# A change to a kernel

A Trainium2 kernel in raw Bass. Each change is traced through the code before it is run; then its result is given, and at the end why.

## The inputs

From the reference program:

~~~python
D_MODEL = 1024
BATCH = 1
SEQ = 256
DEPTH = 1
N_META = 16
EPS = 1e-6
MLA_HEADS = 8
Q_LORA = 384
KV_LORA = 256
QK_NOPE = 64
QK_ROPE = 32
V_DIM = 64
ROPE_BASE = 10000.0
Q_BLOCK = 128
LRU_WIDTH = D_MODEL
LRU_BLOCKS = 8
LRU_BW = LRU_WIDTH // LRU_BLOCKS
CONV_WIDTH = 4
LRU_C = 8.0
N_EXPERTS = 32
TOP_K = 4
D_FF = D_MODEL
SWIGLU_ALPHA = 1.702
SWIGLU_LIMIT = 7.0
EXPERT_BLOCK = 128
OFF_CQ = 0
OFF_CKV = OFF_CQ + Q_LORA
OFF_KR = OFF_CKV + KV_LORA
OFF_RX = OFF_KR + QK_ROPE
OFF_RG = OFF_RX + LRU_WIDTH
OFF_GATE = OFF_RG + LRU_WIDTH
D_IN = OFF_GATE + 2 * D_MODEL
kernel_name = 'hybrid_mla_rglru_moe_meta'
_drawn_inputs = setup_inputs
def setup_inputs(seed: int = 0) -> dict:
    key = jax.random.key(seed)
    ks = jax.random.split(key, 32)
    f32 = jnp.float32
    def nrm(k, shape, scale):
        return jax.random.normal(k, shape, f32) * scale
    def gain(k, shape):
        return 1.0 + 0.01 * jax.random.normal(k, shape, f32)
    L = DEPTH
    a0 = jax.random.uniform(ks[13], (L, LRU_WIDTH), f32, 0.9, 0.999)
    return {
        'x': nrm(ks[0], (BATCH, SEQ, D_MODEL), 1.0),
        'meta_tokens': nrm(ks[1], (N_META, D_MODEL), 1.0),
        'norm_mix_g': gain(ks[2], (L, D_MODEL)),
        'w_in': nrm(ks[3], (L, D_MODEL, D_IN), D_MODEL ** -0.5),
        'b_gate': nrm(ks[4], (L, 2 * D_MODEL), 0.02),
        'q_norm_g': gain(ks[5], (L, Q_LORA)),
        'w_uq': nrm(ks[6], (L, Q_LORA, MLA_HEADS * (QK_NOPE + QK_ROPE)), Q_LORA ** -0.5),
        'kv_norm_g': gain(ks[7], (L, KV_LORA)),
        'w_ukv': nrm(ks[8], (L, KV_LORA, MLA_HEADS * (QK_NOPE + V_DIM)), KV_LORA ** -0.5),
        'w_ao': nrm(ks[9], (L, MLA_HEADS * V_DIM, D_MODEL), (MLA_HEADS * V_DIM) ** -0.5),
        'conv_w': nrm(ks[10], (L, CONV_WIDTH, LRU_WIDTH), CONV_WIDTH ** -0.5),
        'conv_b': nrm(ks[11], (L, LRU_WIDTH), 0.02),
        'w_rg_a': nrm(ks[12], (L, LRU_BLOCKS, LRU_BW, LRU_BW), LRU_BW ** -0.5),
        'b_rg_a': nrm(ks[14], (L, LRU_WIDTH), 0.02),
        'w_rg_x': nrm(ks[15], (L, LRU_BLOCKS, LRU_BW, LRU_BW), LRU_BW ** -0.5),
        'b_rg_x': nrm(ks[16], (L, LRU_WIDTH), 0.02),
        'rg_lambda': jnp.log(a0) - jnp.log1p(-a0),
        'w_ro': nrm(ks[17], (L, LRU_WIDTH, D_MODEL), LRU_WIDTH ** -0.5),
        'w_out': nrm(ks[18], (L, D_MODEL, D_MODEL), D_MODEL ** -0.5),
        'norm_ffn_g': gain(ks[19], (L, D_MODEL)),
        'w_router': nrm(ks[20], (L, D_MODEL, N_EXPERTS), D_MODEL ** -0.5),
        'b_router': nrm(ks[21], (L, N_EXPERTS), 0.01),
        'w_up': nrm(ks[22], (L, N_EXPERTS, D_MODEL, 2 * D_FF), D_MODEL ** -0.5),
        'b_up': nrm(ks[23], (L, N_EXPERTS, 2 * D_FF), 0.02),
        'w_down': nrm(ks[24], (L, N_EXPERTS, D_FF, D_MODEL), D_FF ** -0.5),
        'b_down': nrm(ks[25], (L, N_EXPERTS, D_MODEL), 0.02),
        'norm_final_g': gain(ks[26], (D_MODEL,)),
    }
def setup_inputs(seed=0):
    import zlib
    import numpy as np
    out = dict(_drawn_inputs(seed))
    spreads = {}
    factors = {'b_gate': 3.245,
     'q_norm_g': 4.503,
     'kv_norm_g': 3.686,
     'b_rg_a': 33.802,
     'b_rg_x': 13.977,
     'b_up': 5.218,
     'b_down': 20.99,
     'norm_final_g': 176.431,
     'conv_b': 3.084,
     'norm_ffn_g': 3.097,
     'b_router': 4.33}
    for name, (base, spread) in spreads.items():
        noise = np.random.default_rng([zlib.crc32(name.encode()), seed]).standard_normal(out[name].shape)
        drawn = base * np.exp(spread * noise) if base else spread * noise
        out[name] = __import__('jax').numpy.asarray(drawn.astype(out[name].dtype))
    for name, factor in factors.items():
        out[name] = (out[name] * factor).astype(out[name].dtype)
    return out
~~~

## The kernel

This version passes the check below. Parts that the changes do not touch are left out, as marked.

~~~python
import math
from contextlib import ExitStack
import numpy as np
import concourse.bass as bass
from concourse import mybir
F32 = mybir.dt.float32
I32 = mybir.dt.int32
ALU = mybir.AluOpType
ACT = mybir.ActivationFunctionType
AX_X = mybir.AxisListType.X
P = 128
D = 1024
N_META = 16
SEQ = 256
T = SEQ + N_META
# ... lines 16 to 18 left out
NOPE, ROPE, VD = 64, 32, 64
QD = NOPE + ROPE
# ... lines 21 to 23 left out
E = 32
TOP_K = 4
F = 1024
# ... lines 27 to 33 left out
KT = D // P
QT = Q_LORA // P
KVT = KV_LORA // P
TT = SEQ // P
# ... lines 38 to 42 left out
CAP = 64
BLOCKS = SEQ // CAP
UNROLL = 4
GROUPS = E // UNROLL
# ... lines 47 to 49 left out
NCOL = E * BLOCKS + UNROLL
# ... lines 51 to 58 left out
CA = {}
_n = 0
for _name, _w in (("ident", 128), ("ones", 128), ("mask", 272), ("rot", 32), ("cos", T), ("sin", T)):
# ... lines 62 to 64 left out
CB = {}
_n = 0
for _name, _w in (("upper", 128), ("slot_id", 128), ("pick", NCOL), ("block_base", NCOL)):
    CB[_name] = (_n, _n + _w)
    _n += _w
NCB = _n
def constants():
    a = np.zeros((P, NCA), np.float32)
    a[:, slice(*CA["ident"])] = np.eye(P, dtype=np.float32)
    a[:, slice(*CA["ones"])] = 1.0
    q, k = np.arange(P)[:, None], np.arange(P)[None, :]
    a[:, CA["mask"][0] + 144:CA["mask"][1]] = np.where(k <= q, 0.0, MASKED)
    half = ROPE // 2
    rot = np.zeros((ROPE, ROPE), np.float32)
# ... lines 79 to 81 left out
    a[NOPE:QD, slice(*CA["rot"])] = rot
    inv = (np.float32(ROPE_BASE) ** (-np.arange(0, ROPE, 2, dtype=np.float32) / np.float32(ROPE))).astype(np.float32)
    ang = np.arange(T, dtype=np.float32)[:, None] * inv[None, :]
    a[NOPE:QD, slice(*CA["cos"])] = np.tile(np.cos(ang).astype(np.float32).T, (2, 1))
    a[NOPE:QD, slice(*CA["sin"])] = np.tile(np.sin(ang).astype(np.float32).T, (2, 1))
    b = np.zeros((P, NCB), np.float32)
# ... lines 88 to 94 stand in the diff
    loads = [("in", 0, 256), ("in", 256, 256), ("in", 512, 160), ("in", OFF_RX, 256), ("in", OFF_RG, 256),
             ("uq", 0, 384), ("uq", 384, 384), ("ukv", 0, 1024), ("gates", 0, 2)]
    for p in range(1, 4):
        loads += [("in", OFF_RX + 256 * p, 256), ("in", OFF_RG + 256 * p, 256), ("gates", 2 * p, 2)]
    for p in range(5):
# ... lines 100 to 107 left out
def layer(nc, x_in, meta_in, vec_in, ca_in, cb_in, w_in, w_uq, w_ukv, w_ao, w_rg_a, w_rg_x, w_ro, w_out,
          norm_ffn_g, w_router, b_router, w_exp, b_up, b_down, norm_final_g, out):
    with ExitStack() as ctx:
        def sb(name, shape, dt=F32):
            return ctx.enter_context(nc.sbuf_tensor(name, shape, dt))
        def sem(name):
            return ctx.enter_context(nc.semaphore(name))
        ring = sb("ring", [P, SLOTS, SLOT])
        X = sb("X", [P, TT, D])
# ... lines 117 to 121 left out
        ps = ctx.enter_context(nc.psum_tensor("ps", [P, 8, 512], F32))
        at = [0]
        def view(n, start=None):
            a = at[0] if start is None else start
            if start is None:
                at[0] += n
            assert a + n <= WORK, (a, n)
            return work[:, a:a + n]
        xnT = view(KT * T).rearrange("p (k t) -> p k t", k=KT)
        qh = view(HEADS * SEQ).rearrange("p (h t) -> p h t", h=HEADS)
# ... lines 132 to 134 left out
        cq = view(QT * SEQ).rearrange("p (k t) -> p k t", k=QT)
        ckv_at = at[0]
        ckv = view(KVT * T).rearrange("p (k t) -> p k t", k=KVT)
        oT = view(4 * SEQ).rearrange("p (k t) -> p k t", k=4)
# ... lines 139 to 145 left out
        xg = view(2 * SEQ).rearrange("p (k t) -> p k t", k=2)
        ug = view(2 * SEQ).rearrange("p (k t) -> p k t", k=2)
        gel_at = at[0]
        gel = view(KT * SEQ).rearrange("p (k t) -> p k t", k=KT)
        PT = view(2 * 384, cq_at).rearrange("p (b k q) -> p b k q", b=2, k=3)
        S = view(2 * T, ckv_at).rearrange("p (b t) -> p b t", b=2)
        xs = view(3 * D, rg_at).rearrange("p (k d) -> p k d", k=3)
        metab = view(D, rg_at + 3 * D)
        sqq = view(QT * SEQ, rg_at + 4 * D - 768).rearrange("p (k t) -> p k t", k=QT)
        sqk = view(KVT * T, cq_at + 1312).rearrange("p (k t) -> p k t", k=KVT)
        rq = view(SEQ, rg_at + 1100)
        rk = view(T, rg_at + 1100 + SEQ)
        ropeu = view(2 * SEQ, gel_at + 6 * SEQ).rearrange("p (k t) -> p k t", k=2)
        q_at = KT * T
        vec_rows = view(P, q_at)[0:NVEC, :]
        mT = view(KT * SEQ, rg_at).rearrange("p (k t) -> p k t", k=KT)
        ta = view(4 * SEQ, rg_at + 2 * (T + 3) + 10 * T).rearrange("p (k t) -> p k t", k=4)
        at[0] = 0
        xn2 = view(TT * D).rearrange("p (i d) -> p i d", i=TT)
        gfin = view(D)
        posm = view(TT * NCOL).rearrange("p (i n) -> p i n", i=TT)
        gate = view(TT * NCOL).rearrange("p (i n) -> p i n", i=TT)
        lg = view(TT * E).rearrange("p (i e) -> p i e", i=TT)
        selm = view(TT * E).rearrange("p (i e) -> p i e", i=TT)
        tmp = view(6 * E).rearrange("p (k e) -> p k e", k=6)
        assert at[0] <= q_at + HEADS * SEQ
        at[0] = q_at + HEADS * SEQ
        gffn = view(D)
# ... lines 174 to 188 stand in the diff
        act_h = view(512)
        actT = view(512).rearrange("p (j t) -> p j t", j=4)
        y = view(512)
        assert at[0] <= gel_at
        hT_at = gel_at
        hT = view(KT * SEQ, hT_at).rearrange("p (i k t) -> p i k t", i=TT, k=KT)
        sqx = xn2
        sqf = view(TT * D, hT_at).rearrange("p (i d) -> p i d", i=TT)
        flag_i = sb("flag_i", [1, 1], I32)
        ident = ca[:, slice(*CA["ident"])]
        ones = ca[:, slice(*CA["ones"])]
        maskc = ca[:, slice(*CA["mask"])]
        rotm = ca[NOPE:QD, slice(*CA["rot"])]
        cosT = ca[NOPE:QD, slice(*CA["cos"])]
        sinT = ca[NOPE:QD, slice(*CA["sin"])]
        upper = cb[:, slice(*CB["upper"])]
        slot_id = cb[:, slice(*CB["slot_id"])]
        pick_e = cb[:, slice(*CB["pick"])]
        block_base = cb[:, slice(*CB["block_base"])]
# ... lines 208 to 236 left out
        cmax = col(2)
# ... lines 238 to 240 left out
        slot_loaded = [sem(f"slot_loaded{s}") for s in range(SLOTS)]
        weights_used = sem("weights_used")
        const_in, ident_in, vec_in_s, x_in0, x_in1 = (
            sem(n) for n in ("const_in", "ident_in", "vec_in_s", "x_in0", "x_in1"))
        meta_in_s, moe_in, bdn_in, gfin_in = (
            sem(n) for n in ("meta_in_s", "moe_in", "bdn_in", "gfin_in"))
        dve_chain = sem("dve_chain")
        vecT_done, vec_read, vec_ready, softplus_in, sp_exp = (
            sem(n) for n in ("vecT_done", "vec_read", "vec_ready", "softplus_in", "sp_exp"))
        hc_ready, ssx_set, x0_sumsq, x0_var, x0_std = (
            sem(n) for n in ("hc_ready", "ssx_set", "x0_sumsq", "x0_var", "x0_std"))
        x0s_ready, x_sumsq, x_var, x_std, rsx_ready = (
            sem(n) for n in ("x0s_ready", "x_sumsq", "x_var", "x_std", "rsx_ready"))
        x1s_ready, ms_ready, xT_done, xT_read, xT_read_dve = (
            sem(n) for n in ("x1s_ready", "ms_ready", "xT_done", "xT_read", "xT_read_dve"))
        xs_read = sem("xs_read")
        proj_done, proj_read, lora_sq, lora_sum, lora_var = (
            sem(n) for n in ("proj_done", "proj_read", "lora_sq", "lora_sum", "lora_var"))
        lora_std, lora_ready, krot_done, qrot_done, rope_ready = (
            sem(n) for n in ("lora_std", "lora_ready", "krot_done", "qrot_done", "rope_ready"))
        scores_done, scores_read, rowmax_ready, exp_done, probs_ready = (
            sem(n) for n in ("scores_done", "scores_read", "rowmax_ready", "exp_done", "probs_ready"))
        probsT_done, probsT_ready, attn_done, attn_ready = (
            sem(n) for n in ("probsT_done", "probsT_ready", "attn_done", "attn_ready"))
        conv_ready, gelu_arg, gelu_tanh, gelu_free, lru_tanh = (
            sem(n) for n in ("conv_ready", "gelu_arg", "gelu_tanh", "gelu_free", "lru_tanh"))
        lru_arg, lru_sqrt, recurrence_done = (
            sem(n) for n in ("lru_arg", "lru_sqrt", "recurrence_done"))
        branch_done, branch_read, out_done, h_half, h_sumsq = (
            sem(n) for n in ("branch_done", "branch_read", "out_done", "h_half", "h_sumsq"))
        h_var, h_std, xn2_ready = (
            sem(n) for n in ("h_var", "h_std", "xn2_ready"))
        wr_ready, hT_done, hT_ready, hT_ready2, logits_done = (
            sem(n) for n in ("wr_ready", "hT_done", "hT_ready", "hT_ready2", "logits_done"))
        mask_ready, gexp_done, pos_done, pos_done_read, gate_ready = (
# ... lines 276 to 283 stand in the diff
            sem(n) for n in ("lin_ready", "act_ready", "actT_done", "actT_ready", "y_ready"))
        scat_done, scat_added = (
            sem(n) for n in ("scat_done", "scat_added"))
        last_scat, last_added, f_sumsq, f_var, f_std = (
            sem(n) for n in ("last_scat", "last_added", "f_sumsq", "f_var", "f_std"))
        fin_ready, out_stored = (
            sem(n) for n in ("fin_ready", "out_stored"))
# ... lines 291 to 306 left out
        hosts = hosts[2:] + [("gr", i) for i in range(KT)]
# ... lines 308 to 314 left out
        def _(spe):
            for k in range(3):
                src = x_in[0, P * k:P * k + P, :] if k < 2 else meta_in[:, :]
                if k < 2:
                    spe.dma_start(X[:, k, :], src).then_inc((x_in0, x_in1)[k], 16)
# ... lines 320 to 322 left out
            for n, (kind, a, w) in enumerate(LOADS):
# ... lines 324 to 326 left out
                if kind == "in":
                    parts = [(KT * w, kview[:, :, a:a + w], KT)]
                elif kind == "ro":
                    parts = [(KT * w, w_ro[0].rearrange("(k p) n -> p k n", p=P)[:, :, a:a + w], KT)]
# ... lines 331 to 346 left out
            def expert_loads(it, i):
                for u in range(UNROLL):
                    for c in range(UNITS_E):
                        m = u * PER_EXPERT + SPAN * c
                        s = (M0 + m) % SLOTS
                        spe.wait_ge(weights_used, it * (UNROLL * PER_EXPERT) + (M0 + m - SLOTS + SPAN))
                        spe.dma_start(ring[:, s:s + SPAN, :].rearrange("p s n -> p (s n)"), w_exp[i * UNROLL + u, c, :, :])\
                           .then_inc(slot_loaded[s], 16)
            with spe.Fori(0, GROUPS) as it:
                expert_loads(it, it)
# ... lines 357 to 362 left out
            for i in range(TT):
                spe.wait_ge(fin_ready, i + 1)
                spe.dma_start(out[0, P * i:P * i + P, :], X[:, i, :]).then_inc(out_stored, 16)
            spe.wait_ge(out_stored, 16 * TT)
        @block.gpsimd
        def _(pool):
            pool.wait_ge(attn_ready, NU)
            pool.dma_start(gffn, norm_ffn_g[0:1, :].broadcast_to([P, D])).then_inc(moe_in, 16)
# ... lines 371 to 377 stand in the diff
            pool.wait_ge(h_half, 2 * TT)
            pool.dma_start(gfin, norm_final_g.rearrange("(a d) -> a d", a=1).broadcast_to([P, D])).then_inc(gfin_in, 16)
        @block.tensor
        def _(pe):
# ... lines 382 to 406 left out
            def project(job, c, width, lo, hi, part=0, last=False):
# ... lines 408 to 410 left out
                wv = ring[:, slot_of(n), 0:KT * w].rearrange("p (k n) -> p k n", k=KT)
                for k in range(KT):
                    ins = nc.tensor.matmul(ps[part:part + width, b, 0:hi - lo], wv[:, k, o:o + width],
                                           xnT[:, k, lo:hi], start=(k == 0), stop=(k == KT - 1))
# ... lines 415 to 421 left out
            nc.tensor.transpose(ps[:, 7, 0:NVEC], vec_rows, ident[0:NVEC, 0:NVEC]).then_inc(vecT_done, 1)
            for t in range(3):
                pe.wait_ge((x0s_ready, x1s_ready, ms_ready)[t], 1)
                for i in range(KT):
                    c = slice(P * i, P * i + P)
                    if t == 0 and i == 7:
                        pe.wait_ge(vec_read, 1)
                    if t < 2:
                        nc.tensor.transpose(ps[:, i, N_META + P * t:N_META + P * t + P], xs[:, t, c], ident)
                    else:
                        nc.tensor.transpose(ps[:, i, 0:N_META], xs[0:N_META, 2, c], ident[0:N_META, 0:N_META])\
                          .then_inc(xT_done, 1)
            pe.wait_ge(xT_read, KT // 2)
            pe.wait_ge(xT_read_dve, KT // 2)
# ... lines 436 to 582 left out
            for g in range(2):
# ... lines 584 to 589 left out
                for i in range(4):
                    b = branch_begin()
                    for k in range(4):
                        ins = nc.tensor.matmul(ps[:, b, 0:SEQ], wv[:, k, P * i:P * i + P], oT[:, k, :],
# ... lines 594 to 598 left out
            def turn_h(i):
                for k in range(KT):
                    if k % 4 == 0:
                        pe.wait_ge(h_half, 2 * i + k // 4 + 1)
                    ins = nc.tensor.transpose(ps[:, 4 + 2 * i + k // 4, P * (k % 4):P * (k % 4) + P],
                                              X[:, i, P * k:P * k + P], ident)
                    if k % 4 == 3:
                        ins.then_inc(hT_done, 1)
            def router(i):
                pe.wait_ge(hT_ready, i + 1)
                for k in range(KT):
                    if k == 4:
                        pe.wait_ge(hT_ready2, i + 1)
                    ins = nc.tensor.matmul(ps[:, i, 0:E], hT[:, i, k, :], wr[:, k, :], start=(k == 0), stop=(k == KT - 1))
# ... lines 613 to 637 left out
            router(0)
            turn_h(1)
            router(1)
            pe.wait_ge(mask_ready, 1)
            nc.tensor.matmul(ps[:, 2, 0:E], upper, selm[:, 0, :], start=True, stop=True)
# ... lines 643 to 664 stand in the diff
                    ins = nc.tensor.matmul(ps[:, 6 + c, :], gpickT[CAP * c:CAP * c + CAP, (u + 1) % 2, i, :],
                                           y[CAP * c:CAP * c + CAP, :], start=True, stop=True)
# ... lines 667 to 682 stand in the diff
                    n = it * UNROLL + u
                    w0 = u * PER_EXPERT
                    def loaded(m):
                        s = (M0 + m) % SLOTS
# ... lines 687 to 726 stand in the diff
                        wv = ring[:, s + t % SPAN, :].rearrange("p (k n) -> p k n", k=2)
                        for k in range(2):
                            f = 2 * t + k
                            g, j = f // 4, f % 4
                            for c in range(2):
                                ins = nc.tensor.matmul(ps[CAP * c:CAP * c + CAP, 5, :], actT[:, j, CAP * g:CAP * g + CAP],
# ... lines 733 to 737 left out
            with pe.Fori(0, GROUPS) as it:
                experts(it)
            with pe.If(over > 0):
                with pe.Fori(1, BLOCKS) as j:
                    with pe.Fori(0, GROUPS) as i:
                        experts(j * GROUPS + i)
                pe.wait_ge(y_ready, BLOCKS * E + 1)
                pe.wait_ge(scat_added, TT * BLOCKS * E + 1)
            pe.wait_ge(y_ready, E + 1)
# ... lines 747 to 753 stand in the diff
            act.dma_start(vec_rows, vec_in[:, :]).then_inc(vec_in_s, 16)
            act.dma_start(ca[:, 0:P], ca_in[:, 0:P]).then_inc(ident_in, 16)
            act.dma_start(ca[:, P:], ca_in[:, P:]).then_inc(const_in, 16)
            act.wait_ge(ssx_set, 1)
            nc.scalar.activation(dummy, dummy, ACT.Sqrt)
            act.wait_ge(x_in0, 16)
            nc.scalar.activation(xs[:, 0, :], X[:, 0, :], ACT.Square, accum_out=ssx[:, 0:1]).then_inc(x0_sumsq, 1)
# ... lines 761 to 763 left out
            nc.scalar.activation(xs[:, 1, :], X[:, 1, :], ACT.Square, accum_out=ssx[:, 1:2]).then_inc(x_sumsq, 1)
# ... lines 765 to 772 left out
            nc.scalar.activation(xs[0:N_META, 2, :], metab[0:N_META, :], ACT.Copy, scale=rsx[0:N_META, 2:3])\
              .then_inc(ms_ready, 1)
            act.wait_ge(vec_ready, 1)
            for i in range(0, KT, 2):
                act.wait_ge(xT_done, i + 1)
                nc.scalar.activation(xnT[:, i, :], ps[:, i, 0:T], ACT.Copy, scale=v("norm_mix_g", i)).then_inc(xT_read, 1)
            act.wait_ge(softplus_in, 1)
            nc.scalar.activation(sp[:, 0:8], sp[:, 0:8], ACT.Exp, scale=-1.0).then_inc(sp_exp, 1)
            def read(job):
# ... lines 782 to 785 left out
                if kind == "cq":
                    ins = nc.scalar.activation(cq[:, i, :], ps[:, b, 0:SEQ], ACT.Copy)
                elif kind == "ckv":
                    ins = nc.scalar.activation(ckv[:, i, :], ps[:, b, 0:T], ACT.Copy)
                elif kind == "kr":
                    ins = nc.scalar.activation(kh[NOPE:QD, 0, :], ps[NOPE:QD, b, 0:T], ACT.Copy)
                elif kind == "rx":
# ... lines 793 to 796 left out
                    ins = nc.scalar.activation(rxp[:, i % 2, CONV - 1:], ps[:, b, 0:T], ACT.Copy)
                elif kind == "q":
                    ins = nc.scalar.activation(qh[0:QD, i, :], ps[0:QD, b, 0:SEQ], ACT.Copy)
                elif kind == "k":
                    nc.scalar.activation(kh[0:NOPE, 2 * i, :], ps[0:NOPE, b, 0:T], ACT.Copy)
                    ins = nc.scalar.activation(kh[0:NOPE, 2 * i + 1, :], ps[NOPE:P, b, 0:T], ACT.Copy)
                elif kind == "v":
                    m = min(P, T - P * i)
                    ins = nc.scalar.activation(vtok[0:m, i, :], ps[0:m, b, :], ACT.Copy)
                elif kind == "rg":
                    if i >= 2:
                        act.wait_ge(gelu_free, i // 2)
                    nc.scalar.activation(ug[:, i % 2, :], ps[:, b, 0:SEQ], ACT.Square)
                    ins = nc.scalar.activation(xg[:, i % 2, :], ps[:, b, 0:SEQ], ACT.Copy)
# ... lines 811 to 826 left out
            def attention_read(s):
                if 1 <= s <= NU:
# ... lines 829 to 832 left out
                    nc.scalar.activation(PT[:, r % 2, 0:full, :],
                                         ps[:, 6, 0:P * full].rearrange("p (k q) -> p k q", k=full), ACT.Copy)
                    t, m = kts[-1]
                    nc.scalar.activation(PT[0:m, r % 2, t, :], ps[0:m, 6, P * t:P * t + P], ACT.Copy)\
                      .then_inc(probsT_ready, 1)
                if s >= 2:
# ... lines 839 to 842 left out
                    nc.scalar.activation(oT[o:o + VD, h // 2, P * b:P * b + P], ps[o:o + VD, 6, 3 * P:4 * P], ACT.Copy)\
# ... lines 844 to 886 left out
            for i in range(TT):
                act.wait_ge(h_half, 2 * i + 2)
                if i == 0:
                    nc.scalar.activation(sqx[:, i, :], X[:, i, :], ACT.Square, accum_out=ss2[:, i:i + 1])\
                      .then_inc(h_sumsq, 1)
                act.wait_ge(hT_done, 2 * i + 1)
                nc.scalar.activation(hT[:, i, 0:4, :], ps[:, 4 + 2 * i, :].rearrange("p (k t) -> p k t", k=4),
                                     ACT.Copy).then_inc(hT_ready, 1)
                if i == 1:
                    nc.scalar.activation(sqx[:, i, :], X[:, i, :], ACT.Square, accum_out=ss2[:, i:i + 1])\
                      .then_inc(h_sumsq, 1)
                act.wait_ge(h_var, i + 1)
                nc.scalar.activation(rs2[:, i:i + 1], ss2[:, i:i + 1], ACT.Sqrt).then_inc(h_std, 1)
# ... lines 900 to 907 stand in the diff
            act.wait_ge(gpickT_done, 1)
            nc.scalar.activation(gpickT[:, 0, :, :], ps[:, 5, 0:SEQ].rearrange("p (i t) -> p i t", i=TT),
                                 ACT.Copy).then_inc(gpickT_ready, 1)
# ... lines 911 to 927 stand in the diff
                experts(it)
            act.wait_ge(flag_ready, 1)
            over = act.value_load(flag_i[0:1, 0:1], min_val=0, max_val=1)
            with act.If(over > 0):
# ... lines 932 to 935 left out
            for i in range(TT):
                for c in range(2):
                    act.wait_ge(last_added, 2 * i + c + 1)
                    nc.scalar.activation(sqf[:, i, 512 * c:512 * c + 512], X[:, i, 512 * c:512 * c + 512], ACT.Square,
# ... lines 940 to 943 left out
        def _(dve):
# ... lines 945 to 953 left out
            V.tensor_scalar(ssx[:, 0:1], ssx[:, 0:1], 1.0 / D, EPS, ALU.mult, ALU.add).then_inc(x0_var, 1)
# ... lines 955 to 958 left out
            V.tensor_scalar(xs[:, 0, :], X[:, 0, :], rsx[:, 0:1], None, ALU.mult).then_inc(x0s_ready, 1)
            dve.wait_ge(x_sumsq, 1)
            V.tensor_scalar(ssx[:, 1:2], ssx[:, 1:2], 1.0 / D, EPS, ALU.mult, ALU.add).then_inc(x_var, 1)
            dve.wait_ge(x_std, 1)
            link(V.reciprocal(rsx[:, 1:2], rsx[:, 1:2]))
            V.tensor_scalar(xs[:, 1, :], X[:, 1, :], rsx[:, 1:2], None, ALU.mult).then_inc(x1s_ready, 1)
            dve.wait_ge(x_sumsq, 2)
            V.tensor_scalar(ssx[:, 2:3], ssx[:, 2:3], 1.0 / D, EPS, ALU.mult, ALU.add).then_inc(x_var, 1)
# ... lines 967 to 973 left out
            for i in range(1, KT, 2):
# ... lines 975 to 979 left out
            link(V.tensor_scalar(sp[:, 16:24], sp[:, 0:8], 2.0, None, ALU.add))
# ... lines 981 to 983 left out
            link(V.tensor_scalar(sp[:, 24:32], sp[:, 0:8], 1.0 / 17, 1.0 / 15, ALU.mult, ALU.add))
            for d in (13, 11, 9, 7, 5, 3, 1):
                link(V.tensor_tensor(sp[:, 24:32], sp[:, 24:32], sp[:, 0:8], ALU.mult))
                link(V.tensor_scalar(sp[:, 24:32], sp[:, 24:32], 1.0 / d, None, ALU.add))
            link(V.tensor_tensor(sp[:, 24:32], sp[:, 24:32], sp[:, 16:24], ALU.mult))
            link(V.tensor_scalar(sp[:, 8:16], sp[:, 8:16], 0.0, None, ALU.max))
            link(V.scalar_tensor_tensor(out=sp[:, 24:32], in0=sp[:, 24:32], scalar=2.0, in1=sp[:, 8:16],
                                        op0=ALU.mult, op1=ALU.add))
# ... lines 992 to 994 left out
            dve.wait_ge(xT_done, KT)
# ... lines 996 to 1016 left out
            V.tensor_scalar(rq, ps[:, 4, 0:SEQ], 1.0 / Q_LORA, EPS, ALU.mult, ALU.add).then_inc(lora_var, 1)
            V.tensor_scalar(rk, ps[:, 5, 0:T], 1.0 / KV_LORA, EPS, ALU.mult, ALU.add).then_inc(lora_var, 1)
# ... lines 1019 to 1056 left out
            def gelu_end(p):
                dve.wait_ge(gelu_tanh, p + 1)
                V.scalar_tensor_tensor(out=gel[:, 2 * p:2 * p + 2, :], in0=ug, scalar=1.0, in1=xg,
                                       op0=ALU.add, op1=ALU.mult).then_inc(gelu_free, 1)
            def recur_arg(p):
# ... lines 1062 to 1064 left out
                V.scalar_tensor_tensor(out=th, in0=tr, scalar=1.0, in1=th, op0=ALU.add, op1=ALU.mult).then_inc(lru_arg, 1)
            def recur(p):
# ... lines 1067 to 1069 left out
                V.tensor_tensor_scan(tr[:, 0, :], av[:, 0, :], ti[:, 0, :], 0.0, ALU.mult, ALU.add)
                link(V.tensor_tensor_scan(tr[:, 1, :], av[:, 1, :], ti[:, 1, :], 0.0, ALU.mult, ALU.add))
# ... lines 1072 to 1074 left out
            def softmax_in(s):
# ... lines 1076 to 1081 left out
                ins = V.scalar_tensor_tensor(out=S[:, k, 0:w], in0=ps[:, 4 + k, 0:w], scalar=SCALE,
                                             in1=maskc[:, T - w:T], op0=ALU.mult, op1=ALU.add)
                ins.then_inc(scores_read, 1)
                dve.wait_ge(scores_read, s + 1)
                link(V.tensor_reduce(mx[:, k:k + 1], S[:, k, 0:w], AX_X, ALU.max))
# ... lines 1087 to 1098 left out
            def merge_rec(i):
                dve.wait_ge(proj_read, JOB[("gr", i)] + 1)
                dve.wait_ge(branch_done, i + 1)
                V.scalar_tensor_tensor(out=mT[:, i, :], in0=ta[:, i % 4, :], scalar=1.0, in1=ps[:, (3, 7)[i % 2], 0:SEQ],
                                       op0=ALU.add, op1=ALU.mult).then_inc(branch_read, 1)
            def merge_attn(i):
                dve.wait_ge(proj_read, JOB[("ga", i)] + 1)
                dve.wait_ge(branch_done, KT + i + 1)
                link(V.scalar_tensor_tensor(out=ta[:, i % 4, :], in0=ta[:, i % 4, :], scalar=1.0,
                                            in1=ps[:, (3, 7)[i % 2], 0:SEQ], op0=ALU.add, op1=ALU.mult))
                V.tensor_tensor(mT[:, i, :], mT[:, i, :], ta[:, i % 4, :], ALU.add).then_inc(branch_read, 1)
# ... lines 1110 to 1128 left out
                if kind == "gr" and i % 2 == 1 and i > 1:
                    merge_rec(i - 3)
                    merge_rec(i - 2)
            merge_rec(KT - 2)
            merge_rec(KT - 1)
# ... lines 1134 to 1147 stand in the diff
                dve.wait_ge(logits_done, i + 1)
                link(V.scalar_tensor_tensor(out=lg[:, i, :], in0=ps[:, i, 0:E], scalar=rs2[:, i:i + 1], in1=brt,
                                            op0=ALU.mult, op1=ALU.add))
                return V.max(t8[:, i, :], lg[:, i, :])
            def normed(i):
                V.scalar_tensor_tensor(out=xn2[:, i, :], in0=X[:, i, :], scalar=rs2[:, i:i + 1], in1=gffn,
                                       op0=ALU.mult, op1=ALU.mult).then_inc(xn2_ready, 1)
            for i in range(TT):
# ... lines 1156 to 1158 left out
                    dve.wait_ge(weights_used, M0)
                for c in range(2):
                    xi = X[:, i, 512 * c:512 * c + 512]
                    ins = V.scalar_tensor_tensor(out=xi, in0=ps[:, 2 * i + c, :], scalar=0.5, in1=xi,
                                                 op0=ALU.mult, op1=ALU.add)
# ... lines 1164 to 1170 stand in the diff
                    dve.wait_ge(h_sumsq, i + 1)
                    V.tensor_scalar(ss2[:, i:i + 1], ss2[:, i:i + 1], 1.0 / D, EPS, ALU.mult, ALU.add).then_inc(h_var, 1)
                dve.wait_ge(hT_done, 2 * i + 2)
                V.tensor_copy(hT[:, i, 4:8, :], ps[:, 5 + 2 * i, :].rearrange("p (k t) -> p k t", k=4))\
                 .then_inc(hT_ready2, 1)
                if i == 1:
                    logits(0)
                    dve.wait_ge(h_sumsq, i + 1)
                    V.tensor_scalar(ss2[:, i:i + 1], ss2[:, i:i + 1], 1.0 / D, EPS, ALU.mult, ALU.add).then_inc(h_var, 1)
# ... lines 1180 to 1186 left out
            k4 = t8[:, :, TOP_K - 1:TOP_K].broadcast_to([P, TT, E])
            gt, eq, rank = (tmp[:, 2 * q:2 * q + 2, :] for q in range(3))
            V.tensor_tensor(eq, lg, k4, ALU.is_equal)
            link(V.tensor_tensor(gt, lg, k4, ALU.is_gt))
            link(V.tensor_reduce(ngt, gt, AX_X, ALU.add))
            for i in range(TT):
                ins = V.tensor_tensor_scan(rank[:, i, :], ones[:, 0:E], eq[:, i, :], ngt[:, i:i + 1], ALU.mult, ALU.add)
            link(ins)
            link(V.scalar_tensor_tensor(out=eq, in0=rank, scalar=TOP_K + 0.5, in1=eq, op0=ALU.is_lt, op1=ALU.mult))
            V.tensor_tensor(selm, gt, eq, ALU.add).then_inc(mask_ready, 1)
            normed(1)
            dve.wait_ge(mask_ready, 1)
            dve.wait_ge(pos_done, 1)
            link(V.scalar_tensor_tensor(out=rank, in0=ps[:, 2, 0:TT * E].rearrange("p (i e) -> p i e", i=TT), scalar=1.0,
                                        in1=selm, op0=ALU.add, op1=ALU.mult))
            for j in range(BLOCKS + 1):
                w = min(E, NCOL - E * j)
                bb = block_base[:, E * j:E * j + w].rearrange("p (a n) -> p a n", a=1).broadcast_to([P, TT, w])
                ins = V.scalar_tensor_tensor(out=posm[:, :, E * j:E * j + w], in0=rank[:, :, 0:w], scalar=-1.0,
                                             in1=bb, op0=ALU.add, op1=ALU.subtract)
                if j == 0:
                    link(ins)
                    pick_tokens(0)
            dve.wait_ge(gexp_done, TT)
            link(V.tensor_tensor(lg, lg, selm, ALU.mult))
            link(V.tensor_reduce(esum, lg, AX_X, ALU.add))
            link(V.reciprocal(esum, esum))
            for i in range(TT):
                for j in range(BLOCKS + 1):
                    w = min(E, NCOL - E * j)
                    ins = V.tensor_scalar(gate[:, i, E * j:E * j + w], lg[:, i, 0:w], esum[:, i:i + 1], None, ALU.mult)
            ins.then_inc(gate_ready, 1)
# ... lines 1219 to 1253 stand in the diff
            over = dve.value_load(flag_i[0:1, 0:1], min_val=0, max_val=1)
            with dve.If(over > 0):
                with dve.Fori(1, BLOCKS) as j:
                    with dve.Fori(0, GROUPS) as i:
                        experts(j * GROUPS + i)
# ... lines 1259 to 1265 stand in the diff
                V.tensor_scalar(ssf[:, i:i + 1], ssf[:, i:i + 1], 1.0 / D, EPS, ALU.mult, ALU.add).then_inc(f_var, 1)
            def final_norm(i):
                dve.wait_ge(f_std, i + 1)
                link(V.reciprocal(rsf[:, i:i + 1], rsf[:, i:i + 1]))
                V.scalar_tensor_tensor(out=X[:, i, :], in0=X[:, i, :], scalar=rsf[:, i:i + 1], in1=gfin,
# ... lines 1271 to 1280 left out
_INS = ["x", "meta_tokens", "vec", "ca", "cb", "w_in", "w_uq", "w_ukv", "w_ao", "w_rg_a", "w_rg_x", "w_ro", "w_out",
        "norm_ffn_g", "w_router", "b_router", "w_exp", "b_up", "b_down", "norm_final_g"]
def kernel(**inputs):
    import concourse.bacc as _bacc
    from concourse.bass_utils import run_bass_kernel_spmd as _run
    arrays = {k: np.ascontiguousarray(np.asarray(a)) for k, a in inputs.items()}
    arrays["vec"] = np.concatenate([arrays[name].reshape(rows, P) for name, rows in VEC_ROWS], axis=0)
    arrays["ca"], arrays["cb"] = constants()
    up = arrays.pop("w_up")[0].reshape(E, KT // SPAN, SPAN, P, 2 * F).transpose(0, 1, 3, 2, 4)
    down = arrays.pop("w_down")[0].reshape(E, 4 // SPAN, 2 * SPAN, P, D).transpose(0, 1, 3, 2, 4)
    arrays["w_exp"] = np.concatenate([up.reshape(E, KT // SPAN, P, SPAN * SLOT), down.reshape(E, 4 // SPAN, P, SPAN * SLOT)],
# ... lines 1292 to 1298 left out
    args.append(nc.dram_tensor("out_0_dram", (1, SEQ, D), F32, kind="ExternalOutput").ap())
# ... lines 1300 to 1302 left out
~~~

## The check

Each version is built for the chip and then run in the instruction-level simulator with its race detector on. The run must end, and the outputs must be finite and agree with the reference within bounds. A version can fail by a data race, a semaphore race, a deadlock, NaN or inf, wrong values, a read of memory that it has not written, or a refusal by the build. The simulator fills memory that was never written with NaN and refuses most reads of bytes that still belong to an earlier tile.

## Change 1, to the kernel above

~~~diff
--- before.py
+++ after.py
@@ -88,7 +88,7 @@
     b[:, slice(*CB["upper"])] = np.triu(np.ones((P, P), np.float32), 1)
     b[:, slice(*CB["slot_id"])] = np.arange(P) % CAP
     n = np.arange(NCOL)
-    b[:E, slice(*CB["pick"])] = (n[None, :] % E == np.arange(E)[:, None])
+    b[:2 * E, slice(*CB["pick"])] = (n[None, :] % E == np.arange(2 * E)[:, None] % E)
     b[:, slice(*CB["block_base"])] = CAP * (n // E)
     return a, b
 def mixer_loads():
@@ -174,15 +174,14 @@
         wr = view(KT * E).rearrange("p (k e) -> p k e", k=KT)
         brt = view(E)
         cb = view(NCB)
-        bup = view(2 * F)
+        bup = view(F)
+        xeT = view(2 * KT * P).rearrange("p (b k t) -> p b k t", b=2, k=KT)
         assert at[0] <= ckv_at + KVT * T
         at[0] = ckv_at + KVT * T
         sel = view(2 * CAP).rearrange("p (b t) -> p b t", b=2)
-        pick = view(TT * CAP).rearrange("p (i t) -> p i t", i=TT)
+        pick = view(TT * P).rearrange("p (i u t) -> p i u t", i=TT, u=2)
         gpick = view(TT * P).rearrange("p (i t) -> p i t", i=TT)
         gpickT = view(2 * TT * P).rearrange("p (b i t) -> p b i t", b=2, i=TT)
-        xe = view(512)
-        xeT = view(512).rearrange("p (j t) -> p j t", j=4)
         hg = view(512)
         hl = view(512)
         sg = view(512)
@@ -276,8 +275,8 @@
             sem(n) for n in ("mask_ready", "gexp_done", "pos_done", "pos_done_read", "gate_ready"))
         gateT_done, flag_ready, pick_ready, route_ready = (
             sem(n) for n in ("gateT_done", "flag_ready", "pick_ready", "route_ready"))
-        y_zeroed, gather_done, xe_ready, xeT_done, xeT_ready = (
-            sem(n) for n in ("y_zeroed", "gather_done", "xe_ready", "xeT_done", "xeT_ready"))
+        y_zeroed, gather_done, xeT_ready = (
+            sem(n) for n in ("y_zeroed", "gather_done", "xeT_ready"))
         gpickT_done, gpickT_ready, hidden_read, glu_ready, sig_done = (
             sem(n) for n in ("gpickT_done", "gpickT_ready", "hidden_read", "glu_ready", "sig_done"))
         lin_ready, act_ready, actT_done, actT_ready, y_ready = (
@@ -371,7 +370,8 @@
             pool.dma_start(wr, w_router[0].rearrange("(k p) e -> p k e", p=P)).then_inc(moe_in, 16)
             pool.dma_start(brt, b_router[0:1, :].broadcast_to([P, E])).then_inc(moe_in, 16)
             pool.dma_start(cb, cb_in[:, :]).then_inc(moe_in, 16)
-            pool.dma_start(bup[0:E, :], b_up[0]).then_inc(moe_in, 16)
+            for b in range(2):
+                pool.dma_start(bup[E * b:E * b + E, :], b_up[0, :, F * b:F * b + F]).then_inc(moe_in, 16)
             pool.wait_ge(y_zeroed, 1)
             for c in range(2):
                 pool.dma_start(y[CAP * c:CAP * c + E, :], b_down[0, :, 512 * c:512 * c + 512]).then_inc(bdn_in, 16)
@@ -643,22 +643,23 @@
             nc.tensor.matmul(ps[:, 2, E:2 * E], ones, selm[:, 0, :], start=True, stop=False, skip_group_check=True)
             nc.tensor.matmul(ps[:, 2, E:2 * E], upper, selm[:, 1, :], start=False, stop=True, skip_group_check=True)\
               .then_inc(pos_done, 1)
-            nc.tensor.matmul(ps[:, 3, 0:E], ones, selm[:, 0, :], start=True, stop=False)
-            nc.tensor.matmul(ps[:, 3, 0:E], ones, selm[:, 1, :], start=False, stop=True).then_inc(pos_done, 1)
-            def gather():
-                for c in range(2):
+            nc.tensor.matmul(ps[:, 1, 64:64 + E], ones, selm[:, 0, :], start=True, stop=False)
+            nc.tensor.matmul(ps[:, 1, 64:64 + E], ones, selm[:, 1, :], start=False, stop=True).then_inc(pos_done, 1)
+            def gather(h):
+                for j in range(4):
                     for i in range(TT):
-                        ins = nc.tensor.matmul(ps[CAP * c:CAP * c + CAP, 2, :], pick[:, i, :],
-                                               xn2[:, i, 512 * c:512 * c + 512], start=(i == 0), stop=(i == TT - 1))
+                        ins = nc.tensor.matmul(ps[:, 2 + h, P * j:P * j + P], xn2[:, i, P * (4 * h + j):P * (4 * h + j) + P],
+                                               pick[:, i, :, :], start=(i == 0), stop=(i == TT - 1))
                 ins.then_inc(gather_done, 1)
-            def turn_route():
+            def turn_route(bank, o):
                 for i in range(TT):
-                    ins = nc.tensor.transpose(ps[:, 5, P * i:P * i + P], gpick[:, i, :], ident)
+                    ins = nc.tensor.transpose(ps[:, bank, o + P * i:o + P * i + P], gpick[:, i, :], ident)
                 ins.then_inc(gpickT_done, 1)
-            def turn_gathered():
-                for j in range(4):
-                    ins = nc.tensor.transpose(ps[:, 3, P * j:P * j + P], xe[:, P * j:P * j + P], ident)
-                ins.then_inc(xeT_done, 1)
+            def up_bias(par):
+                for q in range(4):
+                    c, b = q % 2, q // 2
+                    nc.tensor.matmul(ps[CAP * c:CAP * c + CAP, b, :], sel[E * b:E * b + E, par, :],
+                                     bup[E * b:E * b + E, 512 * c:512 * c + 512], start=True, stop=False)
             def scatter(u, i, it):
                 pe.wait_ge(scat_added, (it * UNROLL + u) * TT + (i + 1))
                 for c in range(2):
@@ -667,16 +668,16 @@
                 ins.then_inc(scat_done, 1)
             pe.wait_ge(xn2_ready, TT)
             pe.wait_ge(pick_ready, 1)
-            gather()
+            gather(0)
+            gather(1)
             pe.wait_ge(gate_ready, 1)
             for i in range(TT):
                 ins = nc.tensor.transpose(ps[:, 4, P * i:P * i + P], gate[:, i, 0:P], ident)
             ins.then_inc(gateT_done, 1)
-            pe.wait_ge(xe_ready, 1)
+            pe.wait_ge(route_ready, 1)
+            turn_route(5, 0)
             pe.wait_ge(pos_done_read, 1)
-            turn_gathered()
-            pe.wait_ge(route_ready, 1)
-            turn_route()
+            up_bias(0)
             pe.wait_ge(bdn_in, 32)
             def experts(it):
                 for u in range(UNROLL):
@@ -687,40 +688,35 @@
                         before = sum(32 if LOADS[q][0] == "gates" else 16 for q in range(s, M0, SLOTS))
                         pe.wait_ge(slot_loaded[s], it * (16 * UNROLL * PER_EXPERT // SLOTS) + (before + 16 * (m // SLOTS + 1)))
                         return s
-                    pe.wait_ge(hidden_read, n + 1)
-                    for q in range(4):
-                        c, b = q % 2, q // 2
-                        nc.tensor.matmul(ps[CAP * c:CAP * c + CAP, b, :], sel[0:E, u % 2, :],
-                                         bup[0:E, 512 * q:512 * q + 512], start=True, stop=False)
-                    pe.wait_ge(xeT_ready, n + 1)
                     for k in range(KT):
+                        if u % 2 == 0 and k % 4 == 0:
+                            pe.wait_ge(xeT_ready, n + (k // 4 + 1))
                         if k % SPAN == 0:
                             s = loaded(w0 + k)
-                        g, j = k // 4, k % 4
                         for q in range(4):
                             c, b = q % 2, q // 2
-                            ins = nc.tensor.matmul(ps[CAP * c:CAP * c + CAP, b, :], xeT[:, j, CAP * g:CAP * g + CAP],
+                            ins = nc.tensor.matmul(ps[CAP * c:CAP * c + CAP, b, :], xeT[:, u // 2, k, CAP * (u % 2):CAP * (u % 2) + CAP],
                                                    ring[:, s + k % SPAN, 512 * q:512 * q + 512], start=False, stop=(k == KT - 1))
                         if k % SPAN == SPAN - 1:
                             ins.then_inc(weights_used, SPAN)
                         if k == 1:
                             pe.wait_ge(y_ready, n + 1)
                             scatter(u, 0, it)
-                        if k == 4:
-                            scatter(u, 1, it)
+                    if u % 2 == 0:
+                        pe.wait_ge(pick_ready, it * (UNROLL // 2) + (u // 2 + 2))
+                    pe.wait_ge(gpickT_ready, n + 1)
+                    gather(u % 2)
                     pe.wait_ge(route_ready, n + 2)
-                    pe.wait_ge(xe_ready, n + 1)
-                    gather()
-                    pe.wait_ge(gpickT_ready, n + 1)
-                    turn_route()
+                    pe.wait_ge(hidden_read, n + 1)
+                    up_bias((u + 1) % 2)
                     pe.wait_ge(act_ready, n + 1)
                     for j in range(4):
                         ins = nc.tensor.transpose(ps[:, 4, P * j:P * j + P], act_h[:, P * j:P * j + P], ident)
                     ins.then_inc(actT_done, 1)
-                    pe.wait_ge(xe_ready, n + 2)
-                    turn_gathered()
+                    scatter(u, 1, it)
+                    pe.wait_ge(xeT_ready, n + 2)
+                    turn_route(3 - u % 2, 0)
                     pe.wait_ge(actT_ready, n + 1)
-                    pe.wait_ge(gpickT_ready, n + 2)
                     for t in range(4):
                         if t % SPAN == 0:
                             s = loaded(w0 + KT + t)
@@ -747,7 +743,7 @@
             pe.wait_ge(scat_added, TT * E + 1)
             for i in range(TT):
                 for c in range(2):
-                    nc.tensor.matmul(ps[:, (6 if i == 0 else 0) + c, :], gpickT[CAP * c:CAP * c + CAP, 1, i, :],
+                    nc.tensor.matmul(ps[:, (6 if i == 0 else 4) + c, :], gpickT[CAP * c:CAP * c + CAP, 1, i, :],
                                      y[CAP * c:CAP * c + CAP, :], start=True, stop=True).then_inc(last_scat, 1)
         @block.scalar
         def _(act):
@@ -900,8 +896,10 @@
             act.wait_ge(mask_ready, 1)
             for i in range(TT):
                 nc.scalar.activation(lg[:, i, :], lg[:, i, :], ACT.Exp, bias=nm1[:, i:i + 1]).then_inc(gexp_done, 1)
-            act.wait_ge(gather_done, 1)
-            nc.scalar.activation(xe, ps[:, 2, :], ACT.Copy).then_inc(xe_ready, 1)
+            for h in range(2):
+                act.wait_ge(gather_done, h + 1)
+                nc.scalar.activation(xeT[:, 0, 4 * h:4 * h + 4, :], ps[:, 2 + h, :].rearrange("p (j t) -> p j t", j=4),
+                                     ACT.Copy).then_inc(xeT_ready, 1)
             act.wait_ge(gateT_done, 1)
             nc.scalar.activation(gpickT[:, 1, :, :], ps[:, 4, 0:SEQ].rearrange("p (i t) -> p i t", i=TT),
                                  ACT.Copy).then_inc(y_ready, 1)
@@ -911,17 +909,19 @@
             def experts(it):
                 for u in range(UNROLL):
                     n = it * UNROLL + u
+                    h = u % 2
                     act.wait_ge(glu_ready, n + 1)
                     nc.scalar.activation(sg, hg, ACT.Sigmoid, scale=ALPHA).then_inc(sig_done, 1)
-                    act.wait_ge(gather_done, n + 2)
-                    act.wait_ge(xeT_done, n + 1)
-                    nc.scalar.activation(xe, ps[:, 2, :], ACT.Copy).then_inc(xe_ready, 1)
-                    act.wait_ge(gpickT_done, n + 2)
-                    nc.scalar.activation(gpickT[:, (u + 1) % 2, :, :], ps[:, 5, 0:SEQ].rearrange("p (i t) -> p i t", i=TT),
-                                         ACT.Copy).then_inc(gpickT_ready, 1)
+                    act.wait_ge(gather_done, n + 3)
+                    nc.scalar.activation(xeT[:, 1 - u // 2, 4 * h:4 * h + 4, :],
+                                         ps[:, 2 + h, :].rearrange("p (j t) -> p j t", j=4), ACT.Copy).then_inc(xeT_ready, 1)
                     act.wait_ge(actT_done, n + 1)
                     nc.scalar.activation(actT, ps[:, 4, :].rearrange("p (j t) -> p j t", j=4), ACT.Copy)\
                       .then_inc(actT_ready, 1)
+                    act.wait_ge(gpickT_done, n + 2)
+                    nc.scalar.activation(gpickT[:, (u + 1) % 2, :, :],
+                                         ps[:, 3 - h, 0:SEQ].rearrange("p (i t) -> p i t", i=TT),
+                                         ACT.Copy).then_inc(gpickT_ready, 1)
                     act.wait_ge(weights_used, n * PER_EXPERT + (M0 + PER_EXPERT))
                     nc.scalar.activation(y, ps[:, 5, :], ACT.Copy).then_inc(y_ready, 1)
             with act.Fori(0, GROUPS) as it:
@@ -1134,14 +1134,14 @@
             for i in range(KT):
                 merge_attn(i)
             def pick_tokens(n):
-                for i in range(TT):
-                    ins = V.tensor_scalar(pick[:, i, :], slot_id[:, 0:CAP], posm[:, i, bass.ds(n, 1)], None, ALU.is_equal)
-                ins.then_inc(pick_ready, 1)
+                at_slot = slot_id.rearrange("p (i u t) -> p i u t", i=1, u=2).broadcast_to([P, TT, 2, CAP])
+                wanted = posm[:, :, bass.ds(n, 2)].rearrange("p i (u t) -> p i u t", t=1).broadcast_to([P, TT, 2, CAP])
+                V.tensor_tensor(pick, at_slot, wanted, ALU.is_equal).then_inc(pick_ready, 1)
             def route(n, par):
                 for i in range(TT):
                     V.tensor_scalar(gpick[:, i, :], slot_id, posm[:, i, bass.ds(n, 1)], gate[:, i, bass.ds(n, 1)],
                                     ALU.is_equal, ALU.mult)
-                V.tensor_scalar(sel[0:E, par, :], ones[0:E, 0:CAP], pick_e[0:E, bass.ds(n, 1)], None, ALU.mult)\
+                V.tensor_scalar(sel[0:2 * E, par, :], ones[0:2 * E, 0:CAP], pick_e[0:2 * E, bass.ds(n, 1)], None, ALU.mult)\
                  .then_inc(route_ready, 1)
             t8 = top8.rearrange("p (i k) -> p i k", i=TT)
             def logits(i):
@@ -1164,7 +1164,7 @@
                     ins.then_inc(h_half, 1)
                 if i == 0:
                     V.memset(y, 0.0).then_inc(y_zeroed, 1)
-                    dve.wait_ge(moe_in, 16 * 5)
+                    dve.wait_ge(moe_in, 16 * 6)
                     g8 = vec[:, VEC_AT["norm_ffn_g"]:VEC_AT["norm_ffn_g"] + KT].rearrange("p (k a) -> p k a", a=1)
                     V.tensor_tensor(wr, wr, g8.broadcast_to([P, KT, E]), ALU.mult).then_inc(wr_ready, 1)
                 if i == 0:
@@ -1219,35 +1219,34 @@
             dve.wait_ge(gate_ready, 1)
             route(0, 0)
             dve.wait_ge(pos_done, 2)
-            V.tensor_reduce(cmax[:, 0:1], ps[:, 3, 0:E], AX_X, ALU.max).then_inc(pos_done_read, 1)
+            V.tensor_reduce(cmax[:, 0:1], ps[:, 1, 64:64 + E], AX_X, ALU.max).then_inc(pos_done_read, 1)
             dve.wait_ge(pos_done_read, 1)
             link(V.tensor_scalar(cmax[:, 1:2], cmax[:, 0:1], CAP + 0.5, None, ALU.is_gt))
             V.tensor_copy(flag_i[0:1, 0:1], cmax[0:1, 1:2]).then_inc(flag_ready, 1)
-            dve.sem_inc(hidden_read, 1)
             dve.sem_inc(scat_added, 1)
-            dve.wait_ge(xeT_done, 1)
-            V.tensor_copy(xeT, ps[:, 3, :].rearrange("p (j t) -> p j t", j=4)).then_inc(xeT_ready, 1)
+            def add_scattered(n, i):
+                dve.wait_ge(scat_done, n * TT + (i + 1))
+                xi = X[:, i, :].rearrange("p (c n) -> p c n", c=2)
+                V.tensor_tensor(xi, ps[:, 6:8, :], xi, ALU.add).then_inc(scat_added, 1)
             def experts(it):
                 for u in range(UNROLL):
                     n = it * UNROLL + u
+                    if u % 2 == 0:
+                        dve.wait_ge(gather_done, n + 2)
+                        pick_tokens(n + 2)
                     dve.wait_ge(gpickT_done, n + 1)
-                    pick_tokens(n + 1)
                     route(n + 1, (u + 1) % 2)
-                    for i in range(TT):
-                        dve.wait_ge(scat_done, n * TT + (i + 1))
-                        xi = X[:, i, :].rearrange("p (c n) -> p c n", c=2)
-                        V.tensor_tensor(xi, ps[:, 6:8, :], xi, ALU.add).then_inc(scat_added, 1)
+                    add_scattered(n, 0)
                     dve.wait_ge(weights_used, n * PER_EXPERT + (M0 + KT))
                     V.tensor_scalar(hg, ps[:, 0, :], LIMIT, None, ALU.min).then_inc(glu_ready, 1)
                     V.tensor_scalar(hl, ps[:, 1, :], LIMIT, -LIMIT, ALU.min, ALU.max).then_inc(hidden_read, 1)
-                    dve.wait_ge(hidden_read, n + 2)
+                    dve.wait_ge(hidden_read, n + 1)
                     V.scalar_tensor_tensor(out=hl, in0=hl, scalar=1.0, in1=hg, op0=ALU.add, op1=ALU.mult)\
                      .then_inc(lin_ready, 1)
                     dve.wait_ge(lin_ready, n + 1)
                     dve.wait_ge(sig_done, n + 1)
                     V.tensor_tensor(act_h, hl, sg, ALU.mult).then_inc(act_ready, 1)
-                    dve.wait_ge(xeT_done, n + 2)
-                    V.tensor_copy(xeT, ps[:, 3, :].rearrange("p (j t) -> p j t", j=4)).then_inc(xeT_ready, 1)
+                    add_scattered(n, 1)
             with dve.Fori(0, GROUPS) as it:
                 experts(it)
             dve.wait_ge(flag_ready, 1)
@@ -1259,7 +1258,7 @@
             def add_last(i, c):
                 dve.wait_ge(last_scat, 2 * i + c + 1)
                 xi = X[:, i, 512 * c:512 * c + 512]
-                V.tensor_tensor(xi, ps[:, (6 if i == 0 else 0) + c, :], xi, ALU.add).then_inc(last_added, 1)
+                V.tensor_tensor(xi, ps[:, (6 if i == 0 else 4) + c, :], xi, ALU.add).then_inc(last_added, 1)
             def final_var(i):
                 dve.wait_ge(f_sumsq, 2 * i + 2)
                 link(V.tensor_tensor(ssf[:, i:i + 1], ssh[:, 2 * i:2 * i + 1], ssh[:, 2 * i + 1:2 * i + 2], ALU.add))
~~~

### Trace

1. The diff in order.
- `pick` constants now fill rows 0..63.
- `bup` shrinks to F; `xeT` becomes [P,2,8,128] in the first region; `pick` is [P,2,2,64]; `xe` goes.
- Semaphores `xe_ready` and `xeT_done` go.
- Pool: two `bup` DMAs, so `moe_in` reaches 96.
- PE: count matmuls move from bank 3 to bank 1, columns 64..95. `gather(h)` writes bank 2+h already transposed. `turn_route(bank, o)` and `up_bias(par)` are new. The prologue and expert body are reordered. The last scatter of i=1 uses banks 4 and 5.
- ACT: `xeT` copies, and the `gpickT` copy after `actT`.
- DVE: paired `pick_tokens`, 64-row `sel`, `add_scattered`, and no first `hidden_read` increment.

2. Space. NCOL = 32*4+4 = 132, NCB = 128+128+264 = 520. First region: 1024+256+32+520+1024+2048 = 4904 words. It runs to the end of `ckv`. By their uses, `kh` is 8*272 = 2176 and `vtok` 3*512 = 1536, with `cq` 768 and `ckv` 544: 5024. Margin 120 words, 480 bytes. The `kh` and `vtok` declarations are left out, so this sum rests on the shapes used. The second region goes from 5120 to 4224 words, under the old use.

3. Do the moved buffers land on live data? `bup` now occupies words 1832..2855 on 64 partitions, in `kh`/`vtok`; Pool waits `attn_ready` NU, after the last attention reads. `xeT` covers the rest of `vtok`, `cq` and `ckv`, written only in the expert prologue. `y` moves down 896 words to 3712..4223 from the start of `oT`. If `rg_at` directly follows `oT` (its line is left out), `mT` ends at 3072 and `ta` starts at 4294, so the memset after the first output block meets neither. `hg` and the others are written after both `h_half` rounds.

4. Bias values. Old column 512*q equals 1024*b + 512*c. New `bup[E * b:..., 512 * c:...]` holds `b_up[0, :, F * b:...]` there: equal. `sel` rows 32..63 come from `pick_e` rows 32..63, which hold the `% E` pattern. Both operands start at partition 32*b, a legal row group, and different row groups b go to different banks. DVE waits 16*6 for gffn, wr, brt, cb and two bup DMAs, six of them, before `wr_ready`; the PE wait on that is unprinted, but `route_ready` comes from later DVE work anyway.

5. `pick_tokens(n)`: `slot_id` as [P,1,2,64] and `posm[:, :, ds(n,2)]` as [P,2,2,1] both broadcast to [P,2,2,64], three free dims, which fits the 3-D patterns the Trainium skill gives for the two-tensor form in its page on DVE scalar operands. Highest index: n = 126 gives columns 128 and 129 of 132. `pick_tokens(0)` reads columns 0 and 1 after the link on j=0.

6. `gather(h)` computes xn2ᵀ·pick: 128 features by 128 slots, feature block 4h+j, two experts of 64 slots. Four groups share one bank. Could a later start spoil an earlier group? The PSUM page of the Trainium skill says a start clears bits, not data, for the bank; each group is finished after i=1, so nothing is lost.

7. `pick` reuse. Trip n=0: DVE waits `gather_done` 2, which the prologue gives, and raises `pick_ready` to 2; PE waits 0+0+2 = 2. Trip n=2: DVE waits 4 (2 + experts 0 and 1), PE waits 3. Trip n=30: DVE waits 32, PE waits 14+1+2 = 17. Odd u reuses the same pair.

8. `xeT` reuse. The prologue writes buffer 0, `xeT_ready` 2. Experts 0 and 1 write halves 0 and 1 of buffer 1, giving 3 and 4; expert 2 waits 3 at k=0 and 4 at k=4. Expert 2's copy overwrites buffer 0 after `gather_done` 5, raised behind expert 1's and 2's matmuls on PE, whose matmuls complete in program order. Expert 3 reads what expert 2 already waited for. No half is read unwritten.

9. Banks 2 and 3. Expert n gathers into 2+h; expert n-1's `turn_route(3 - u % 2, 0)` wrote that same bank. PE waits `gpickT_ready` n+1 first, raised by the copy in expert n-1 (prologue for n=0). Then `turn_route` writes 3-h, last gathered by n-1; the wait `xeT_ready` n+2 covers that copy. In the prologue, bank 2 was read by DVE before `pick_ready`, and bank 3 was drained before `h_half`.

10. Bank 1 and bank 0. Do the counts at columns 64..95 disturb `router(1)`? PE passes `mask_ready` first, after DVE read the logits. `cmax` reads after `pos_done` 2 and raises `pos_done_read`; PE waits it before `up_bias(0)`. In the loop `up_bias` waits `hidden_read` n+1. With the initial increment gone, counts are 1 after expert 0 and 32 after 31, so both this wait and DVE's own wait before reading `hl` are exact.

11. Banks 4 and 5. Bank 4's prologue read raises `y_ready` 1, awaited at k==1. Bank 5's prologue route is read before `gpickT_ready` 1, awaited before expert 0's gather, so dropping the n+2 wait leaves it covered; later `y_ready` n+1 covers it.

12. The late `scatter(u, 1)` reads `y` and `gpickT[(u+1)%2]`. `y` is overwritten after the down matmuls. `gpickT` is overwritten after `gpickT_done` n+2, from `turn_route`, issued after this scatter. Both hold. `scat_added`: start 1; trip 0 needs 1 then 2; trip 31 needs 63 then 64; the end needs 65.

13. `gpick` and `sel`: route(n+1) waits `gpickT_done` n+1. The `sel` slot it rewrites was last read by `up_bias` in expert n-2 (prologue for n=1), before expert n-1's `turn_route`. Closed.

14. Is there a cycle? Apart from the weight loads, PE in expert n needs, in order: earlier xeT copies (for even u), earlier y, `add_scattered(n-1, 1)`, pick (for even u), the n-1 gpickT copy, route(n+1), `hidden_read`, `act_ready`, `add_scattered(n, 0)`, `xeT_ready` n+2, `actT_ready`. DVE reaches `hidden_read` after scatter 0 and the up matmuls, both issued earlier on PE. ACT needs `gather_done` n+3, issued before the act transposes; its `gpickT_done` wait follows `actT_ready`. DVE's last add needs scatter 1, after `act_ready`. Every wait points backwards.

15. Ending. The extra `up_bias` leaves banks 0 and 1 open and unread; the last scatter uses 6, 7, 4, 5, released by `scat_added` 65 and `y_ready` 33. `gpickT[1]` holds expert 31, written in expert 30. In the overflow path the counts continue with it = j*8+i.

16. Forecast: no fault was found. The riskiest new access is the gather into a bank just used by a route transpose, closed by `pe.wait_ge(gpickT_ready, n + 1)` and, the other way, `pe.wait_ge(xeT_ready, n + 2)`. The residual doubt is the tight first region and the unprinted declarations. The version should pass.

Verdict before the run: it passes the check (chance of passing: 88 in 100).

### Result

The version passed the check. It also gave the right result on a Trainium2 chip.

## Why change 1 passed

A near version failed with a data race:

~~~text
PsumBankConflict: PSUM bank conflict (core 0): Activation READ(ps) and the earlier PE WRITE(ps) both use PSUM bank 4, partitions 0-31, and nothing orders them: the earlier instruction is PE instruction #682 and engine Activation is only synchronized with PE instructions through #680.
Prior Instruction I-1516 :  PE Matmult out=[dt.float32@ps_set+2432:[[4096, 128], [1, 128]]] in=[dt.float32@ca_set:[[1104, 128], [1, 128]], dt.float32@work_set+9760:[[16800, 128], [1, 128]]] start_tensor_calc=True stop_tensor_calc=True is_transpose=True tile_size=(128, 128) tile_position=(0, 0)  update:S[gpickT_done]++1
[cut]
~~~

From that version to this one:

~~~diff
--- before.py
+++ after.py
@@ -676,5 +676,5 @@
             ins.then_inc(gateT_done, 1)
             pe.wait_ge(route_ready, 1)
-            turn_route(4, SEQ)
+            turn_route(5, 0)
             pe.wait_ge(pos_done_read, 1)
             up_bias(0)
@@ -744,5 +744,5 @@
             for i in range(TT):
                 for c in range(2):
-                    nc.tensor.matmul(ps[:, (6 if i == 0 else 0) + c, :], gpickT[CAP * c:CAP * c + CAP, 1, i, :],
+                    nc.tensor.matmul(ps[:, (6 if i == 0 else 4) + c, :], gpickT[CAP * c:CAP * c + CAP, 1, i, :],
                                      y[CAP * c:CAP * c + CAP, :], start=True, stop=True).then_inc(last_scat, 1)
         @block.scalar
@@ -905,5 +905,5 @@
                                  ACT.Copy).then_inc(y_ready, 1)
             act.wait_ge(gpickT_done, 1)
-            nc.scalar.activation(gpickT[:, 0, :, :], ps[:, 4, SEQ:2 * SEQ].rearrange("p (i t) -> p i t", i=TT),
+            nc.scalar.activation(gpickT[:, 0, :, :], ps[:, 5, 0:SEQ].rearrange("p (i t) -> p i t", i=TT),
                                  ACT.Copy).then_inc(gpickT_ready, 1)
             def experts(it):
@@ -1259,5 +1259,5 @@
                 dve.wait_ge(last_scat, 2 * i + c + 1)
                 xi = X[:, i, 512 * c:512 * c + 512]
-                V.tensor_tensor(xi, ps[:, (6 if i == 0 else 0) + c, :], xi, ALU.add).then_inc(last_added, 1)
+                V.tensor_tensor(xi, ps[:, (6 if i == 0 else 4) + c, :], xi, ALU.add).then_inc(last_added, 1)
             def final_var(i):
                 dve.wait_ge(f_sumsq, 2 * i + 2)
~~~

The easiest place to break is the prologue. PE turns `gate` into `ps[:, 4, P * i:P * i + P]`, waits `route_ready`, and at once turns the first `gpick`. ACT meanwhile may still be copying `ps[:, 4, 0:SEQ]` into `gpickT[:, 1, :, :]` behind `act.wait_ge(gateT_done, 1)`. `route_ready` comes from DVE and says nothing about that copy. `turn_route(5, 0)` keeps the new write out of bank 4.

The near version had `turn_route(4, SEQ)`: other columns, same bank. The message's write at `ps_set+2432` is 4 * 512 + 384, the second route transpose, #682, which carries `gpickT_done`. ACT was ordered only through #680, likely the transpose that raised `gateT_done`. The message does not print which read; the `gateT` copy is likely, because the later copy waits `gpickT_done`.

The rule is in the message and in the Trainium skill's PSUM page: two engines on one bank and quadrant collide even at disjoint columns. On a chip the near version would risk that collision (not run).

Bank 5 is free there. Its `hT` tail was read before `hT_ready2`, which `router(0)` awaits. It is next used by the down projection, after `pe.wait_ge(gpickT_ready, n + 1)`.

The trace in hindsight. The forecast was right. Step 11 came nearest: it closes bank 5's later reuse and bank 4's read through `y_ready` 1. It does not say that ACT's copy from bank 4 can overlap the first route transpose, which is what choosing bank 5 makes safe. Step 16 ranked the loop's banks 2 and 3 first instead; that order also holds.

Step 3 is false in "written only in the expert prologue": ACT also writes `xeT[:, 1 - u // 2, ...]` in every expert.

Steps 2 and 3 rested on left-out declarations. The message's `work_set+9760` fits step 2's sum: 2176 + 2048 + 5024 + 128 + 256 + 128 = 9760. The passed build settles the space doubt.

To carry over. When a transpose's PSUM output is placed beside data in the same quadrant that another engine is still copying out, check for a wait that covers that copy by bank and quadrant, not by column; without one, add it or use another bank or quadrant that is already drained.
